# Layer-0 mixer rescheduled: the fourth GLU tile and its convolution work, the interleaving pattern of the mLSTM phase, and the priorities of gates and cell

A Trainium2 kernel in Tile, reviewed for correctness before it was run.

## The reference

~~~python
import jax
import jax.numpy as jnp
from jax import lax
import numpy as np
D_MODEL = 1024
BATCH = 1
SEQ = 512
DEPTH = 2
GRID_W = 64
CTX_LEN = 256
EPS = 1e-6
CONV_DIM = 512
CONV_WIDTH = 31
MLSTM_HEADS = 4
MLSTM_QK = 64
MLSTM_V = 128
MLSTM_CHUNK = 64
AB_SIZES = (CONV_DIM, CONV_DIM, MLSTM_HEADS * MLSTM_QK, MLSTM_HEADS * MLSTM_QK,
            MLSTM_HEADS * MLSTM_V, MLSTM_HEADS * MLSTM_V, 4 * MLSTM_HEADS)
AB_IN = sum(AB_SIZES)
AB_OUT = CONV_DIM + MLSTM_HEADS * MLSTM_V
MLA_HEADS = 16
MLA_Q_LORA = 512
MLA_KV_LORA = 256
MLA_NOPE = 64
MLA_ROPE = 32
MLA_V = 64
MLA_QK = MLA_NOPE + MLA_ROPE
MLA_IN = MLA_Q_LORA + MLA_KV_LORA + MLA_ROPE
ROPE_BASE = 10000.0
ATTN_BLOCK = 128
FFN_DIM = 2816
FFN_CONV_WIDTH = 3
kernel_name = 'hybrid_conformer_mlstm_mla_prefix_dit'
def _split_cols(a, sizes):
    return jnp.split(a, np.cumsum(sizes)[:-1].tolist(), axis=-1)
def _rms(x):
    xf = x.astype(jnp.float32)
    return (xf * lax.rsqrt(jnp.mean(xf * xf, axis=-1, keepdims=True) + EPS)).astype(x.dtype)
def _layer_norm(x, g, b):
    xf = x.astype(jnp.float32)
    mu = jnp.mean(xf, axis=-1, keepdims=True)
    var = jnp.mean(jnp.square(xf - mu), axis=-1, keepdims=True)
    return ((xf - mu) * lax.rsqrt(var + EPS)).astype(x.dtype) * g + b
def _modulate(x, shift, scale):
    return _rms(x) * (1 + scale) + shift
def _dwconv(x, w, b):
    k, ch = w.shape
    pad = (k - 1) // 2
    y = lax.conv_general_dilated(x, w[:, None, :].astype(x.dtype), (1,), [(pad, k - 1 - pad)],
                                 dimension_numbers=('NWC', 'WIO', 'NWC'), feature_group_count=ch)
    return y + b
def _zero_state(batch):
    return (jnp.zeros((batch, MLSTM_HEADS, MLSTM_V, MLSTM_QK), jnp.float32),
            jnp.zeros((batch, MLSTM_HEADS, MLSTM_QK), jnp.float32),
            jnp.zeros((batch, MLSTM_HEADS), jnp.float32))
def _mlstm_chunkwise(q, k, v, log_i, log_f, state):
    bsz, nh, t, _ = q.shape
    nc = t // MLSTM_CHUNK
    def chunks(a):
        return jnp.moveaxis(a.reshape(bsz, nh, nc, MLSTM_CHUNK, *a.shape[3:]), 2, 0)
    lower = jnp.tril(jnp.ones((MLSTM_CHUNK, MLSTM_CHUNK), bool))
    def step(carry, inp):
        c_mat, n_vec, m = carry
        qj, kj, vj, li, lf = inp
        b = jnp.cumsum(lf, axis=-1)
        log_d = jnp.where(lower, b[..., :, None] - b[..., None, :] + li[..., None, :], -jnp.inf)
        log_inter = b + m[..., None]
        m_row = jnp.maximum(log_inter, jnp.max(log_d, axis=-1))
        s = jnp.einsum('bhid,bhjd->bhij', qj, kj) * jnp.exp(log_d - m_row[..., None])
        inter = jnp.exp(log_inter - m_row)
        num = jnp.einsum('bhij,bhjv->bhiv', s, vj) + inter[..., None] * jnp.einsum('bhvd,bhid->bhiv', c_mat, qj)
        den = jnp.sum(s, axis=-1) + inter * jnp.einsum('bhd,bhid->bhi', n_vec, qj)
        h = num / jnp.maximum(jnp.abs(den), jnp.exp(-m_row))[..., None]
        b_last = b[..., -1]
        log_w = b_last[..., None] - b + li
        m_new = jnp.maximum(b_last + m, jnp.max(log_w, axis=-1))
        w = jnp.exp(log_w - m_new[..., None])
        decay = jnp.exp(b_last + m - m_new)
        c_new = decay[..., None, None] * c_mat + jnp.einsum('bhj,bhjv,bhjd->bhvd', w, vj, kj)
        n_new = decay[..., None] * n_vec + jnp.einsum('bhj,bhjd->bhd', w, kj)
        return (c_new, n_new, m_new), h
    state, h = lax.scan(step, state, (chunks(q), chunks(k), chunks(v), chunks(log_i), chunks(log_f)))
    return jnp.moveaxis(h, 0, 2).reshape(bsz, nh, t, -1), state
def _flip(t):
    return jnp.flip(t, axis=2)
def _ab_project(h, w_in, gate_bias):
    a, g, q, k, v, o, gates = _split_cols(h @ w_in, AB_SIZES)
    def heads(t, d):
        return t.reshape(*t.shape[:2], -1, d).transpose(0, 2, 1, 3).astype(jnp.float32)
    q = heads(q, MLSTM_QK)
    k = heads(k, MLSTM_QK) * (MLSTM_QK ** -0.5)
    v = heads(v, MLSTM_V)
    gates = (gates + gate_bias).astype(jnp.float32).transpose(0, 2, 1)
    ig_f, fg_f, ig_b, fg_b = jnp.split(gates, 4, axis=1)
    fwd = (ig_f, jax.nn.log_sigmoid(fg_f))
    bwd = (ig_b, jax.nn.log_sigmoid(fg_b))
    return a, g, q, k, v, o, fwd, bwd
def _conformer_mlstm_mixer(h_lat, h_ctx, w_in, gate_bias, conv_w, conv_b, ln_g, ln_b,
                           head_gain, w_out, with_ctx_out):
    lat = _ab_project(h_lat, w_in, gate_bias)
    ctx = _ab_project(h_ctx, w_in, gate_bias)
    zero = _zero_state(h_lat.shape[0])
    def scans(p, init_f, init_b):
        _, _, q, k, v, _, fwd, bwd = p
        h_f, st_f = _mlstm_chunkwise(q, k, v, fwd[0], fwd[1], init_f)
        h_b, st_b = _mlstm_chunkwise(_flip(q), _flip(k), _flip(v), _flip(bwd[0]), _flip(bwd[1]), init_b)
        return h_f + _flip(h_b), st_f, st_b
    h_ctx_seq, st_f, st_b = scans(ctx, zero, zero)
    h_lat_seq, _, _ = scans(lat, st_f, st_b)
    def merge(p, h_seq):
        a, g, _, _, _, o, _, _ = p
        u = _dwconv(a * jax.nn.sigmoid(g), conv_w, conv_b)
        u = jax.nn.silu(_layer_norm(u, ln_g, ln_b))
        hm = _rms(h_seq).transpose(0, 2, 1, 3)
        hm = hm.reshape(*hm.shape[:2], -1).astype(o.dtype) * head_gain * jax.nn.sigmoid(o)
        return jnp.concatenate([u, hm], axis=-1) @ w_out
    y_lat = merge(lat, h_lat_seq)
    y_ctx = merge(ctx, h_ctx_seq) if with_ctx_out else None
    return y_lat, y_ctx
def _axial_rope_tables(rows):
    row = jnp.repeat(jnp.arange(rows, dtype=jnp.float32), GRID_W)
    col = jnp.tile(jnp.arange(GRID_W, dtype=jnp.float32), rows)
    half = MLA_ROPE // 2
    inv_freq = ROPE_BASE ** (-jnp.arange(0, half, 2, dtype=jnp.float32) / half)
    ang = jnp.concatenate([row[:, None] * inv_freq, col[:, None] * inv_freq], axis=-1)
    return jnp.cos(ang), jnp.sin(ang)
def _rope_tail(t, cos, sin):
    nope, r = t[..., :MLA_NOPE], t[..., MLA_NOPE:]
    r = r.reshape(*r.shape[:-1], -1, 2)
    c = cos[None, :, None, :].astype(t.dtype)
    s = sin[None, :, None, :].astype(t.dtype)
    r1, r2 = r[..., 0], r[..., 1]
    rot = jnp.stack([r1 * c - r2 * s, r1 * s + r2 * c], axis=-1).reshape(*nope.shape[:-1], MLA_ROPE)
    return jnp.concatenate([nope, rot], axis=-1)
def _block_attention(q, k, v):
    bsz, tq, nh, dk = q.shape
    nb = tq // ATTN_BLOCK
    qb = jnp.moveaxis(q.reshape(bsz, nb, ATTN_BLOCK, nh, dk), 1, 0)
    scale = dk ** -0.5
    def one_block(qi):
        s = jnp.einsum('bqhd,bkhd->bhqk', qi, k).astype(jnp.float32) * scale
        p = jax.nn.softmax(s, axis=-1).astype(v.dtype)
        return jnp.einsum('bhqk,bkhd->bqhd', p, v)
    out = lax.map(one_block, qb)
    return jnp.moveaxis(out, 0, 1).reshape(bsz, tq, nh * v.shape[-1])
def _mla_mixer(h_lat, h_ctx, cos, sin, w_in, q_norm, kv_norm, w_uq, w_ukv, q_gain, k_gain,
               w_out, with_ctx_out):
    def queries(cq, rotate):
        q = (_rms(cq) * q_norm) @ w_uq
        q = _rms(q.reshape(*q.shape[:2], MLA_HEADS, MLA_QK)) * q_gain
        return _rope_tail(q, cos, sin) if rotate else q
    def keys_values(ckv, k_rope, rotate):
        ukv = ((_rms(ckv) * kv_norm) @ w_ukv).reshape(*ckv.shape[:2], MLA_HEADS, MLA_NOPE + MLA_V)
        k_nope, v = ukv[..., :MLA_NOPE], ukv[..., MLA_NOPE:]
        k_rope = jnp.broadcast_to(k_rope[:, :, None, :], (*k_nope.shape[:3], MLA_ROPE))
        k = _rms(jnp.concatenate([k_nope, k_rope], axis=-1)) * k_gain
        return (_rope_tail(k, cos, sin) if rotate else k), v
    cq_l, ckv_l, kr_l = _split_cols(h_lat @ w_in, (MLA_Q_LORA, MLA_KV_LORA, MLA_ROPE))
    ckv_c, kr_c = _split_cols(h_ctx @ w_in[:, MLA_Q_LORA:], (MLA_KV_LORA, MLA_ROPE))
    k_l, v_l = keys_values(ckv_l, kr_l, True)
    k_c, v_c = keys_values(ckv_c, kr_c, False)
    k_all = jnp.concatenate([k_c, k_l], axis=1)
    v_all = jnp.concatenate([v_c, v_l], axis=1)
    y_lat = _block_attention(queries(cq_l, True), k_all, v_all) @ w_out
    y_ctx = None
    if with_ctx_out:
        q_c = queries(h_ctx @ w_in[:, :MLA_Q_LORA], False)
        y_ctx = _block_attention(q_c, k_c, v_c) @ w_out
    return y_lat, y_ctx
def _conv_ffn(h, w_in, conv_w, conv_b, w_out):
    g, val = jnp.split(h @ w_in, 2, axis=-1)
    return (jax.nn.gelu(_dwconv(g, conv_w, conv_b), approximate=True) * val) @ w_out
def setup_inputs(seed: int = 0) -> dict:
    key = jax.random.key(seed)
    ks = iter(jax.random.split(key, 32))
    n_even = (DEPTH + 1) // 2
    n_odd = DEPTH // 2
    f32 = jnp.float32
    def nrm(shape, scale):
        return jax.random.normal(next(ks), shape, f32) * scale
    def gain(shape):
        return 1.0 + nrm(shape, 0.1)
    inp = {}
    inp['x'] = nrm((BATCH, SEQ, D_MODEL), 1.0)
    inp['c'] = nrm((BATCH, D_MODEL), 1.0)
    inp['ctx'] = nrm((BATCH, CTX_LEN, D_MODEL), 1.0)
    inp['c_ctx'] = nrm((D_MODEL,), 1.0)
    inp['ada_w'] = nrm((DEPTH, D_MODEL, 6 * D_MODEL), 0.5 * D_MODEL ** -0.5)
    inp['ada_b'] = nrm((DEPTH, 6 * D_MODEL), 0.02)
    inp['ab_w_in'] = nrm((n_even, D_MODEL, AB_IN), D_MODEL ** -0.5)
    ig = nrm((n_even, 2, 1, MLSTM_HEADS), 0.1)
    fg = jnp.linspace(3.0, 6.0, MLSTM_HEADS, dtype=f32) + nrm((n_even, 2, 1, MLSTM_HEADS), 0.1)
    inp['ab_gate_bias'] = jnp.concatenate([ig, fg], axis=2).reshape(n_even, 4 * MLSTM_HEADS)
    inp['ab_conv_w'] = nrm((n_even, CONV_WIDTH, CONV_DIM), CONV_WIDTH ** -0.5)
    inp['ab_conv_b'] = nrm((n_even, CONV_DIM), 0.02)
    inp['ab_ln_g'] = gain((n_even, CONV_DIM))
    inp['ab_ln_b'] = nrm((n_even, CONV_DIM), 0.02)
    inp['ab_head_gain'] = gain((n_even, MLSTM_HEADS * MLSTM_V))
    inp['ab_w_out'] = nrm((n_even, AB_OUT, D_MODEL), AB_OUT ** -0.5)
    inp['mla_w_in'] = nrm((n_odd, D_MODEL, MLA_IN), D_MODEL ** -0.5)
    inp['mla_q_norm'] = gain((n_odd, MLA_Q_LORA))
    inp['mla_kv_norm'] = gain((n_odd, MLA_KV_LORA))
    inp['mla_w_uq'] = nrm((n_odd, MLA_Q_LORA, MLA_HEADS * MLA_QK), MLA_Q_LORA ** -0.5)
    inp['mla_w_ukv'] = nrm((n_odd, MLA_KV_LORA, MLA_HEADS * (MLA_NOPE + MLA_V)), MLA_KV_LORA ** -0.5)
    inp['mla_q_gain'] = gain((n_odd, MLA_QK))
    inp['mla_k_gain'] = gain((n_odd, MLA_QK))
    inp['mla_w_out'] = nrm((n_odd, MLA_HEADS * MLA_V, D_MODEL), (MLA_HEADS * MLA_V) ** -0.5)
    inp['ffn_w_in'] = nrm((DEPTH, D_MODEL, 2 * FFN_DIM), D_MODEL ** -0.5)
    inp['ffn_conv_w'] = nrm((DEPTH, FFN_CONV_WIDTH, FFN_DIM), FFN_CONV_WIDTH ** -0.5)
    inp['ffn_conv_b'] = nrm((DEPTH, FFN_DIM), 0.02)
    inp['ffn_w_out'] = nrm((DEPTH, FFN_DIM, D_MODEL), FFN_DIM ** -0.5)
    return inp
def reference(x, c, ctx, c_ctx, ada_w, ada_b, ab_w_in, ab_gate_bias, ab_conv_w, ab_conv_b,
              ab_ln_g, ab_ln_b, ab_head_gain, ab_w_out, mla_w_in, mla_q_norm, mla_kv_norm,
              mla_w_uq, mla_w_ukv, mla_q_gain, mla_k_gain, mla_w_out, ffn_w_in, ffn_conv_w,
              ffn_conv_b, ffn_w_out):
    rows = x.shape[1] // GRID_W
    cos, sin = _axial_rope_tables(rows)
    xl, xc = x, ctx
    for layer in range(DEPTH):
        last = layer == DEPTH - 1
        j = layer // 2
        mod_l = jnp.split((jax.nn.silu(c) @ ada_w[layer] + ada_b[layer])[:, None, :], 6, axis=-1)
        mod_c = jnp.split(jax.nn.silu(c_ctx) @ ada_w[layer] + ada_b[layer], 6, axis=-1)
        h_lat = _modulate(xl, mod_l[0], mod_l[1])
        h_ctx = _modulate(xc, mod_c[0], mod_c[1])
        if layer % 2 == 0:
            y_lat, y_ctx = _conformer_mlstm_mixer(
                h_lat, h_ctx, ab_w_in[j], ab_gate_bias[j], ab_conv_w[j], ab_conv_b[j],
                ab_ln_g[j], ab_ln_b[j], ab_head_gain[j], ab_w_out[j], not last)
        else:
            y_lat, y_ctx = _mla_mixer(
                h_lat, h_ctx, cos, sin, mla_w_in[j], mla_q_norm[j], mla_kv_norm[j], mla_w_uq[j],
                mla_w_ukv[j], mla_q_gain[j], mla_k_gain[j], mla_w_out[j], not last)
        xl = xl + mod_l[2] * y_lat
        xl = xl + mod_l[5] * _conv_ffn(_modulate(xl, mod_l[3], mod_l[4]), ffn_w_in[layer],
                                       ffn_conv_w[layer], ffn_conv_b[layer], ffn_w_out[layer])
        if not last:
            xc = xc + mod_c[2] * y_ctx
            xc = xc + mod_c[5] * _conv_ffn(_modulate(xc, mod_c[3], mod_c[4]), ffn_w_in[layer],
                                           ffn_conv_w[layer], ffn_conv_b[layer], ffn_w_out[layer])
    return xl
_drawn_inputs = setup_inputs
def setup_inputs(seed=0):
    import zlib
    import numpy as np
    out = dict(_drawn_inputs(seed))
    spreads = {}
    factors = {'ab_conv_b': 8.0,
     'ab_ln_g': 3.12,
     'ab_ln_b': 8.0,
     'ab_head_gain': 4.607,
     'mla_q_norm': 8.0,
     'mla_kv_norm': 8.0,
     'mla_q_gain': 8.0,
     'mla_k_gain': 8.0,
     'ffn_conv_b': 8.0}
    for name, (base, spread) in spreads.items():
        noise = np.random.default_rng([zlib.crc32(name.encode()), seed]).standard_normal(out[name].shape)
        drawn = base * np.exp(spread * noise) if base else spread * noise
        out[name] = jnp.asarray(drawn.astype(out[name].dtype))
    for name, factor in factors.items():
        out[name] = (out[name] * factor).astype(out[name].dtype)
    return out
~~~

## The kernel before

This version passed the check below.

Parts that the change does not touch are left out, as marked.

~~~python
from contextlib import ExitStack
import numpy as np
import concourse.bass as bass
import concourse.tile as tile
from concourse import mybir
from concourse.masks import make_identity
F32 = mybir.dt.float32
F32R = mybir.dt.float32r
I32 = mybir.dt.int32
AF = mybir.ActivationFunctionType
ALU = mybir.AluOpType
AX = mybir.AxisListType
P = 128
D = 1024
KD = D // P
LAT = 512
CTX = 256
T = LAT + CTX
NT = T // P
NTL = LAT // P
LSEG = (0, LAT, 0)
CSEG = (LAT, T, 1)
BOTH = (LSEG, CSEG)
EVEN = ((0, T // 2, 0), (T // 2, T, 0))
HSEG = ((0, LAT // 2, 0), (LAT // 2, LAT, 0))
EPS = 1e-6
CW = 31
PADC = CW // 2
CONVW = PADC + LAT + PADC + CTX + PADC
CONVO = LAT + PADC + CTX
NF = 22
FFN = NF * P
QK = 96
ROPE = 32
NOPE = 64
GRID_W = 64
NEG = -1.0e30
WPRIO = 300
AOS = 5
SLB = 6
PADB = 6
TAP = 8
MH = 2
CPRIO = 100
ADB = 3
PAT0 = 'c' + 'mtttt' * 2 + 'c' + 'mtttt' * 3 + 'omttttmtttt' + 'F' + 'omlmlomlmlo' + 'mlml' * 8
PAT = 'UUUvUfUfUfsUsW'
KO = 3
KVQ = (3,3,1,0)
QQ = (1,1,1,1,1,0,0,0)
HQ = (2,2)
PQ = (0,0,0,0,2,2,2,2)
RPR = 500
NRM = 4
NRF = 3
MTB = 5
KDL = 2
KDN = 1
VB = 3
PTB = 4
SZ0 = [4,4,4,4,6]
SZ1 = [4,4,4,4,3,3]
TLG = 2
AFR = 4
RUNS = (0, 0, 4, 4, 1, 1, 5, 5, 2, 2, 6, 3, 3, 7)
WIDE = {"S": (2, 4)}
MLSTM = {"S": (2, 2), "M": (2, 2)}
VW = P + 1
XW = NT * VW + 2
ORDER = ((4, 5, 0, 1, 2, 3), (5, 4, 3, 2, 1, 0))
ATTN = {"S": (2, 2), "T": (1, 4)}
class Net:
    def __init__(self, tc, d, out, ctx, dump=None):
        self.tc = tc
        self.nc = tc.nc
        self.d = d
        self.out = out
        self.ctx = ctx
        self.dump = dump or (lambda *a: None)
        self.n = 0
        self.bg = []
        self.late = []
        self.rows = {}
        self.lo_eng = tc.nc.vector
    def name(self, s):
        self.n += 1
        return f"{s}_{self.n}"
    def sel_row(self, t):
        i = RUNS.index(t) * 64
        return self.runs[:6, i:i + P]
    def sel_two(self, t):
        i = (RUNS.index(t) + 1) * 64
        return self.runs[:, i:i + P]
    def mm(self, out, lhsT, rhs, start, stop):
        self.nc.tensor.matmul(out, lhsT=lhsT, rhs=rhs, start=start, stop=stop)
    def act(self, out, in_, func=AF.Copy, **kw):
        self.nc.scalar.activation(out, in_, func, **kw)
    def tt(self, out, a, b, op):
        self.nc.vector.tensor_tensor(out, a, b, op=op)
    def stt(self, out, a, s, b, op0, op1, **kw):
        self.nc.vector.scalar_tensor_tensor(out, a, s, b, op0=op0, op1=op1, **kw)
    def psum_pool(self, es, tags):
        self.pp = es.enter_context(self.tc.tile_pool(name=self.name("psum"), bufs=1, space=bass.MemoryType.PSUM))
        self.ptags = tags
    def pt(self, tag, s="ps"):
        banks, bufs = self.ptags[tag]
        return self.pp.tile([P, 512 * banks], F32, tag=tag, bufs=bufs, name=self.name(s))
    def psum(self, s="ps"):
        return self.pt("S", s)
    def psum_even(self, s="ps"):
        return self.psum(s)[:, 512 - T // 2:512 + T // 2]
    def psum1(self, s="ps"):
        return self.pt("T" if "T" in self.ptags else "S", s)
    def step(self, n):
        self.late = [g for g in self.late if next(g, None)]
        while n > 0 and self.bg:
            try:
                n = 0 if next(self.bg[0]) else n - 1
            except StopIteration:
                self.bg.pop(0)
    def flush(self):
        while self.bg or self.late:
            self.step(1000)
    def split(self, src, hi, lo):
        self.act(hi, src)
        self.tt(lo, src, hi.bitcast(F32), ALU.subtract)
    def xtile(self, name, w=T):
        return self.xp.tile([P, XW], F32, tag="x", name=name)[:, :w]
    def weights(self, w, r0, nk, c0, cn, prio=WPRIO):
        n = nk * cn
        with self.tc.high_priority(offset=prio):
            raw = self.wp.tile([P, 1024], F32, tag="wr", name=self.name("wr"))
            hi = self.wp.tile([P, 1024], F32R, tag="wh", name=self.name("wh"))
            lo = self.wp.tile([P, 1024], F32R, tag="wl", name=self.name("wl"))
            rv = raw[:, :n].rearrange("p (k c) -> p k c", k=nk)
            self.nc.sync.dma_start(rv, w[r0 * P:(r0 + nk) * P, c0:c0 + cn].rearrange("(k p) c -> p k c", p=P))
            self.act(hi[:, :n], raw[:, :n])
            self.lo_eng.tensor_tensor(lo[:, :n], raw[:, :n], hi[:, :n].bitcast(F32), op=ALU.subtract)
        return (hi[:, :n].rearrange("p (k c) -> p k c", k=nk), lo[:, :n].rearrange("p (k c) -> p k c", k=nk))
    def proj(self, ps, wt, m0, xs, nk, segs, first=True, last=True, k0=0, mn=P):
        wh, wl = wt
        for k in range(nk):
            xh, xl = xs[k0 + k]
            for j, (w, x) in enumerate(((wh, xh), (wh, xl), (wl, xh))):
                for s, e, _ in EVEN if segs == BOTH else segs:
                    self.mm(ps[:mn, s:e], w[:, k, m0:m0 + mn], x[:, s:e],
                            first and k == 0 and j == 0, last and k == nk - 1 and j == 2)
    def proj_tok(self, ps, wt, w0, wn, xs, t, nk, first=True, last=True, k0=0):
        wh, wl = wt
        for k in range(nk):
            xh, xl = xs[k0 + k]
# ... lines 152 to 154 left out
    def ahead(self, gen, prio):
        while True:
            with self.tc.high_priority(offset=prio):
                if next(gen, self) is self:
                    return
            yield
    def rsqrt(self, out, ss, dim, shape, eng=None):
        a, z = (self.small.tile(shape, F32, tag=n + str(shape), bufs=1, name=self.name(n)) for n in ("ra", "rz"))
# ... lines 163 to 182 left out
    def rstd_split(self, pa, t0, t1, dim, eng=None):
        r2 = self.small.tile([8, P], F32, tag="rsh", bufs=2, name=self.name("rs2"))[:6]
# ... lines 185 to 193 left out
    def norm_rows(self, seg):
        with self.tc.high_priority(offset=RPR):
            self.rows[seg] = self.rstd_rows(self.ss, seg[0] // P, seg[1] // P, D)
    def sumsq(self, x, k, seg, pool, tag, **kw):
# ... lines 198 to 200 left out
        else:
            sq = pool.tile([P, T], F32, tag=tag, name=self.name("sq"), **kw)
# ... lines 203 to 215 left out
    def modulate(self, xs, layer, m_shift, m_scale, segs, hs, pool, tag, pb, ks):
        mc = self.mods[layer]
        for s, e, v, k in [(*g, k) for g in segs for k in ks] if len(segs) == 1 else [(*g, k) for k in ks for g in segs]:
                u = pool.tile([P, T], F32, tag=tag, name=self.name("u"))
# ... lines 220 to 231 left out
    def ada_rows(self, ps):
        rows = self.small.tile([P, 512], F32, tag="arow", bufs=1, name=self.name("arow"))
# ... lines 234 to 240 left out
    def ada_first(self, h, pool):
        w = self.d["ada_w"][0]
        for mod in (1, 0):
            ps = self.psum("pada")
            c0 = mod * D + h * 512
            for k in range(0, KD, 4):
                raw = pool.tile([P, 4, 512], F32, tag="wa", bufs=AFR, name=self.name("wa"))
# ... lines 248 to 251 left out
    def ada_pe(self, layer, mods, pool):
        w = self.d["ada_w"][layer]
        units = [(mod, h) for mod in mods for h in range(2)]
        def load(mod, h):
            raws = [pool.tile([P, 4, 512], F32, tag="wa", bufs=ADB, name=self.name("wa")) for _ in range(2)]
# ... lines 257 to 302 left out
    def ada_bias(self, p2, layer, mod, k1, n):
# ... lines 304 to 307 left out
        if mod in (1, 4):
            tmp = self.small.tile([P, KD, 2], F32, tag="amod", name=self.name("amod"))[:, :n]
# ... lines 310 to 313 left out
    def setup(self):
        nc, tc, d, ctx = self.nc, self.tc, self.d, self.ctx
        cp = self.cp = ctx.enter_context(tc.tile_pool(name="const", bufs=1))
        self.small = ctx.enter_context(tc.tile_pool(name="small", bufs=2))
        self.xp = ctx.enter_context(tc.tile_pool(name="xp", bufs=KD))
        self.wp = ctx.enter_context(tc.tile_pool(name="wp", bufs=3))
        self.dp = ctx.enter_context(tc.tile_pool(name="dram", bufs=1, space=bass.MemoryType.DRAM))
        def ctile(shape, name, dt=F32):
            return cp.tile(shape, dt, name=name)
# ... lines 323 to 344 left out
    def setup_c(self, st, sl):
        nc = self.nc
        def ctile(shape, name, dt=F32):
            return self.cp.tile(shape, dt, name=name)
        pa = self.cols_of(st, 64)
        self.cc = ctile([P, KD, 2], "cc")
        ch, th = (sl.tile([P, T], F32, tag="s", name=n)[:, :16] for n in ("ch", "th"))
# ... lines 352 to 371 left out
    def params_load(self, sl):
        nc, d, rows = self.nc, self.d, self.rows_of
        st = sl.tile([P, T], F32, tag="s", name="params")
# ... lines 375 to 383 left out
        self.gbias = self.cp.tile([P, 1], F32, name="gbias")
# ... lines 385 to 389 left out
    def params(self, st, n):
# ... lines 391 to 394 left out
        par = self.cp.tile([P, 4 * P], F32, name="par")
# ... lines 396 to 407 left out
    def load_x(self, pool, sl):
# ... lines 409 to 413 left out
        st = sl.tile([P, T], F32, tag="s", name="st")
# ... lines 415 to 417 left out
        for t in range(NT):
            toks.append(pool.tile([P, T], F32, tag="h", name=self.name("xtok")))
            nc.sync.dma_start(toks[t], src(t, 0, T))
        for t in range(0, NT, 3):
            rest = pool.tile([P, T], F32, tag="h", name=self.name("xtok"))
# ... lines 423 to 425 left out
        ss = self.small.tile([P, 2, NT], F32, tag="ssx", bufs=1, name="ssx")
        sq = [(j, t) for j in range(2) for t in range(NT)]
        for j, t in sq:
            x = toks[6 + t // 3][:, t % 3 * 256:t % 3 * 256 + 256] if j else toks[t]
            sq = sl.tile([P, T], F32, tag="s", name=self.name("sq"))[:, :x.shape[1]]
            self.act(sq, x, AF.Square, accum_out=ss[:, j, t:t + 1])
        self.setup_c(st, sl)
        r = self.small.tile([P, NT], F32, tag="rsx", bufs=1, name="rsx")
        self.tt(r, ss[:, 0], ss[:, 1], ALU.add)
        self.rsqrt(r, r, D, [P, NT])
        for k in range(KD):
            ps = self.psum("px")
            for t in range(NT):
                x = toks[t][:, k * P:(k + 1) * P] if k < 6 else toks[6 + t // 3][:, (t % 3 * 2 + k - 6) * P:][:, :P]
                nc.tensor.transpose(ps[:, t * P:(t + 1) * P], x, self.ident)
            if k % 2:
                self.act(xs[k], ps[:, :T])
            else:
                nc.vector.tensor_copy(xs[k], ps[:, :T])
        return xs, r
    def mixer0(self, pes):
        nc, tc, d = self.nc, self.tc, self.d
        win = d["ab_w_in"][0]
        segs = both = BOTH
        with ExitStack() as es:
            sl = es.enter_context(tc.tile_pool(name="sl", bufs=SLB))
            pad = es.enter_context(tc.tile_pool(name="pad", bufs=PADB))
            gsm = es.enter_context(tc.tile_pool(name="gsm", bufs=1))
            def slot(s, dt=F32):
                return sl.tile([P, T], dt, tag="s", name=self.name(s))
            def pslot(s, dt=F32):
                return pad.tile([P, 816], dt, tag="p", name=self.name(s))
            hes = ExitStack()
            hpa = hes.enter_context(tc.tile_pool(name="hpa", bufs=8, side="right"))
            with ExitStack() as xes:
                ad = xes.enter_context(tc.tile_pool(name="ad", bufs=1, side="right"))
                xs, rstd = self.load_x(hpa, sl)
                par = self.params_load(sl)
                self.ada_first(0, ad)
                pb = self.psum("pb")
                rows = self.psum("pr")[:6, :P]
                nc.tensor.transpose(rows, rstd, self.ident)
                rx = self.small.tile([8, P], F32, tag="rsh", bufs=2, name="rx")[:6]
                nc.vector.tensor_copy(rx, rows)
                self.rstd_all((rx, 0, NT), pb)
                hs = []
                def normed(ks, pool):
                    hs.extend((pool.tile([P, T], F32R, tag="h", name=self.name("hh")),
                               pool.tile([P, T], F32R, tag="h", name=self.name("hl"))) for k in ks)
                    self.modulate(xs, 0, 0, 1, segs, hs, sl, "s", pb, ks)
                self.ada_first(1, ad)
                self.lo_eng = nc.gpsimd
                w0 = [self.weights(win, 0, KD, c0, P, 0) for c0 in (0, 512)]
                normed(range(4), hpa)
                p0 = self.psum_even("pa"), self.psum_even("pg")
                def glu_first(k0, k1):
                    for k in range(k0, k1):
                        for ps, w in zip(p0, w0):
                            self.proj(ps, tuple(x[:, k:k + 1] for x in w), 0, hs, 1, both, k == 0, k == KD - 1, k)
                g16 = slot("g16")[:, :KD * 16].rearrange("p (k c) -> p k c", k=KD)
                nc.sync.dma_start(g16, win[:, 2560:2576].rearrange("(k p) c -> p k c", p=P))
                glu_first(0, 4)
            hp = hes.enter_context(tc.tile_pool(name="hp", bufs=8, side="right"))
            mp = es.enter_context(tc.tile_pool(name="mp", bufs=1))
            normed(range(4, KD), hp)
            gwh, gwl = self.gate_weights(g16)
            def conv_taps(ct, up, acc):
                self.act(acc[:, :CONVO], up[:, 0:CONVO], AF.Identity, scale=self.convw[:, ct:ct + 1],
                         bias=self.convw[:, 124 + ct:125 + ct])
                for k in range(1, CW):
                    nc.vector.scalar_tensor_tensor(acc[:, :CONVO], up[:, k:k + CONVO], self.convw[:, 4 * k + ct:4 * k + ct + 1],
                                             acc[:, :CONVO], op0=ALU.mult, op1=ALU.add)
                    yield
            accs = []
            def glu(ct):
                if ct == 0:
                    pa, pg = p0
                    glu_first(4, KD)
                    self.params(*par)
                else:
                    pa, pg = self.psum_even("pa"), self.psum_even("pg")
                    for ps, c0 in ((pa, 0), (pg, 512)):
                        self.proj(ps, self.weights(win, 0, KD, c0 + ct * P, P), 0, hs, KD, both)
                        if c0 == 0:
                            yield
                sg = slot("sg")
                self.act(sg, pg[:, :T], AF.Tanh, scale=0.5)
                up = pslot("up")
                nc.gpsimd.memset(up[:, 0:PADC], 0.0)
                nc.gpsimd.memset(up[:, PADC + LAT:2 * PADC + LAT], 0.0)
                nc.gpsimd.memset(up[:, 2 * PADC + T:CONVW], 0.0)
                self.stt(up[:, PADC:PADC + LAT], sg[:, :LAT], 1.0, pa[:, :LAT], ALU.add, ALU.mult)
                self.stt(up[:, 2 * PADC + LAT:2 * PADC + T], sg[:, LAT:T], 1.0, pa[:, LAT:T], ALU.add, ALU.mult)
                acc = pslot("acc")
                accs.append(acc)
                self.bg.append(conv_taps(ct, up, acc))
            for _ in glu(0):
                pass
            xd = self.dp.tile([KD, P, T], F32, name="xd")
            for k in range(KD):
                nc.sync.dma_start(xd[k], xs[k])
            self.step(TAP)
            pgt = self.psum_even("pgt")
            self.proj(pgt, (gwh, gwl), 0, hs, KD, both, mn=100)
            self.step(TAP)
            gg = self.gates(pgt, gsm, slot)
            next(gg)
            for _ in glu(1):
                self.step(TAP)
            self.step(TAP)
            q, k = self.qkproj(win, hs)
            for _ in glu(2):
                self.step(TAP)
            self.step(TAP)
            v1 = self.vproj(win, hs)
            G = next(gg)
            pes.close()
            pes = ExitStack()
            self.psum_pool(pes, MLSTM)
            so = mp.tile([P, 4, T], F32, name="so")
            def gate_o():
                for m in range(4):
                    w = self.weights(win, 0, KD, 2048 + m * P, P)
                    ps = self.psum_even("po")
                    self.proj(ps, w, 0, hs, KD, both)
                    self.act(so[:, m], ps[:, :T], AF.Tanh, scale=0.5)
                    yield
            cell = self.mlstm(G, q, k, v1, so, mp)
            ln = self.layer_norm(accs, uh := [], slot, pslot)
            cell = self.ahead(cell, CPRIO)
            gens = {"c": [glu(3)], "o": [gate_o()], "m": [cell], "l": [ln]}
            def run(kind):
                while gens[kind]:
                    if next(gens[kind][0], self) is not self:
                        return
                    gens[kind].pop(0)
                    if kind == "c":
                        return
            for o in PAT0:
                if o == "t":
                    self.step(1)
                elif o == "F":
                    self.flush()
                else:
                    run(o)
            while gens["l"]:
                run("l")
            hes.close()
            with ExitStack() as oes:
                oa = oes.enter_context(tc.tile_pool(name="oa", bufs=1, side="right"))
                for _ in self.ada_pe(0, (2, 3, 4), oa):
                    run("m")
            ob = es.enter_context(tc.tile_pool(name="ob", bufs=1, side="right"))
            wout = d["ab_w_out"][0]
            pss = []
            for m in range(MH):
                w = self.weights(wout, 0, 4, m * P, P)
                pss.append(self.psum_even("pab"))
                self.proj(pss[m], w, 0, uh, 4, both, last=False)
            while gens["m"]:
                run("m")
            hm = []
            for h in range(4):
                hi = ob.tile([P, T], F32R, name=self.name("hmh"))
                gain = self.hgain[:, h:h + 1]
                self.act(hi, so[:, h], AF.Copy, scale=gain)
                lo = ob.tile([P, T], F32R, name=self.name("hml"))
                self.stt(lo, so[:, h], gain, hi.bitcast(F32), ALU.mult, ALU.subtract)
                hm.append((hi, lo))
            xs = []
            for k in range(KD):
                xs.append(self.xtile(f"xr{k}"))
                nc.gpsimd.dma_start(xs[k], xd[k])
            ins = uh + hm
            def otile(n, b, dt=F32):
                return ob.tile([P, T], dt, tag=n, bufs=b, name=self.name(n))
            self.bg.extend(self.ada_gemv(0, m, 2, otile, 512) for m in (5,))
            for m in range(KD - KDL):
                k0 = 4 if m < MH else 0
                w = self.weights(wout, k0, KD - k0, m * P, P)
                ps = pss[m] if m < MH else self.pt("MS"[m // 2 % 2], "pab")[:, 512 - T // 2:512 + T // 2]
                self.proj(ps, w, 0, ins, KD - k0, both, first=not k0, k0=k0)
                self.residual(xs[m], ps, 0, 2, m, both)
                for seg in both:
                    self.sumsq(xs[m], m, seg, ob, "sq", bufs=2)
                self.step(AOS)
            ws = {m: self.weights(wout, 0, KD, m * P, P) for m in range(KD - KDL, KD)}
            for seg in both:
                for m, w in ws.items():
                    if seg is CSEG and m == KD - KDN:
                        self.norm_rows(LSEG)
                    ps = self.psum("pab")
                    self.proj(ps, w, 0, ins, KD, (seg,))
                    self.residual(xs[m], ps, 0, 2, m, (seg,))
                    self.sumsq(xs[m], m, seg, ob, "sq", bufs=2)
            self.flush()
            self.lo_eng = nc.vector
            pes.close()
        return xs
    def gate_weights(self, g16):
        nc = self.nc
        gwh = self.wp.tile([P, 1024], F32R, tag="wh", name="gwh")
        gwl = self.wp.tile([P, 1024], F32R, tag="wl", name="gwl")
        nc.gpsimd.memset(gwh.bitcast(F32)[:, :800], 0.0)
        nc.gpsimd.memset(gwl.bitcast(F32)[:, :800], 0.0)
        gwh = gwh[:, :800].rearrange("p (k c) -> p k c", k=KD)
        gwl = gwl[:, :800].rearrange("p (k c) -> p k c", k=KD)
        for i, p0 in enumerate((0, 64, 32, 96)):
            self.split(g16[:, :, 4 * i:4 * i + 4], gwh[:, :, p0:p0 + 4], gwl[:, :, p0:p0 + 4])
        return gwh, gwl
    def qkproj(self, win, hs):
        out = [None] * 4
        for m in (0, 2, 1, 3):
            w = self.weights(win, 0, KD, 1024 + m * P, P)
            ps = self.psum_even("pqk")
            self.proj(ps, w, 0, hs, KD, BOTH)
            out[m] = self.xtile(self.name("qk"))
            self.act(out[m], ps[:, :T], AF.Copy, scale=1.0 if m < 2 else 0.125)
            self.step(TAP)
        return out[:2], out[2:]
    def vproj(self, win, hs):
        nc = self.nc
        vs = [self.xtile(self.name("v1"), NT * VW) for _ in range(4)]
        for x in vs:
            nc.gpsimd.memset(x.rearrange("p (n c) -> p n c", c=VW)[:, :, P:], 1.0)
        def v1(pr, t):
            return vs[2 * pr + t // 3][:, t % 3 * 2 * VW:][:, :2 * VW]
        pst = [self.psum(f"pv{i}") for i in range(3)]
        for c in range(4):
            w = self.weights(win, 2 * c, 2, 1536, 512)
            for t in range(NT):
                self.proj_tok(pst[t // 2][:, (t % 2) * 512:(t % 2) * 512 + 512], w, 0, 512, hs, t, 2,
                              c == 0, c == 3, 2 * c)
            self.step(TAP)
        for t in range(NT):
            for pr in range(2):
# ... lines 662 to 664 left out
    def gates(self, pgt, gsm, slot):
        nc = self.nc
        R = 36
# ... lines 668 to 671 left out
        def cells(s):
            x = gsm.tile([R, NT], F32, name=s)
# ... lines 674 to 676 left out
        fgb = self.small.tile([R, 1], F32, tag="fgb", name="fgb")
# ... lines 678 to 721 left out
        ad = self.dp.tile([2, NT, 4, P], F32, name="ad")
# ... lines 723 to 734 left out
        dd = self.dp.tile([2, 4, NT], F32, name="dd")
        qd = self.dp.tile([2, 4, T], F32, name="qd")
        dcol = gsm.tile([P, 2, 2, NT], F32, name="dcol")
# ... lines 738 to 748 left out
        cc, wc, em = (gsm.tile([P, NT, 2, 4], F32, name=n) for n in ("ccol", "wcol", "em"))
# ... lines 750 to 754 left out
    def layer_norm(self, accs, uh, slot, pslot):
        nc = self.nc
        regs = ((0, LAT, 0), (LAT, T, PADC))
        def eng(ct):
            return nc.gpsimd if ct < 2 else nc.vector
        s1 = pslot("s1")
        self.tt(s1[:, :CONVO], accs[0][:, :CONVO], accs[1][:, :CONVO], ALU.add)
# ... lines 762 to 769 left out
        yield
        for ct in range(4):
            a = accs[ct]
            for s, e, o in regs:
                eng(ct).tensor_tensor(a[:, s:e], s1[:, s:e], a[:, s + o:e + o], op=ALU.add)
            yield
            sq = slot("lsq")
            self.act(sq[:, :T], a[:, :T], AF.Square)
            if ct == 0:
                pa = self.psum1("pr")
            self.sum_rows(pa, sq, 0, NT, ct == 0, ct == 3)
        rows = self.rstd_split(pa, 0, NT, 512)
        yield
# ... lines 783 to 785 left out
        yield
        for ct in range(4):
            a = accs[ct][:, :T]
            eng(ct).tensor_tensor(a, a, rs[:, :T], op=ALU.mult)
            yield
            t = slot("th")
            self.act(t, a, AF.Tanh, scale=self.lng[:, ct:ct + 1], bias=self.lnb[:, ct:ct + 1])
            eng(ct).tensor_scalar(a, a, self.lng[:, ct:ct + 1], self.lnb[:, ct:ct + 1], op0=ALU.mult, op1=ALU.add)
            yield
            self.stt(a, t, 1.0, a, ALU.add, ALU.mult)
            hi, lo = slot("uh", F32R), pslot("ul", F32R)[:, :T]
            uh.append((hi, lo))
            self.act(hi, a)
            eng(ct).tensor_tensor(lo, a, hi.bitcast(F32), op=ALU.subtract)
            yield
    def mlstm(self, G, q, k, v1, so, mp):
# ... lines 802 to 804 left out
        cb = mp.tile([P, 5, 2, W2], F32, name="cb")
        cf = mp.tile([P, 2, W2], F32, name="cf")
# ... lines 807 to 810 left out
        def update(i, t, old, new):
# ... lines 812 to 814 left out
            kw = mp.tile([P, 4, 64], F32, tag="kw", bufs=1, name=self.name("kw"))
# ... lines 816 to 832 left out
        def finish(t0, hu, ss):
            r = self.small.tile([P, 8], F32, tag="hr", bufs=2, name=self.name("hr"))
# ... lines 835 to 848 left out
        for s, t in enumerate(ORDER[0]):
            sb = ORDER[1].index(t)
            ex = [mp.tile([P, 4, P], F32, tag="ex", bufs=3, name=self.name("ex")) for _ in range(2)]
# ... lines 852 to 858 left out
            ib = mp.tile([P, 2, 2, P], F32, tag="ib", bufs=2, name=self.name("ib"))
# ... lines 860 to 874 left out
            if s % 2 == 0:
                hu = []
                ss = self.small.tile([P, 8], F32, tag="hss", bufs=2, name=self.name("hss"))
            j = s % 2
            hu.append(mp.tile([P, 4, P], F32, tag="hu", bufs=3, name=self.name("hu")))
            for pr in range(2):
# ... lines 881 to 888 left out
                dr = self.small.tile([P, 2, 2], F32, tag="dr", name=self.name("dr"))
# ... lines 890 to 892 left out
                for b in range(2):
# ... lines 894 to 896 left out
                    jk = mp.tile([P, P], F32, tag="jk", bufs=1, name=self.name("jk"))
# ... lines 898 to 908 left out
    def ffn(self, layer, xs, segs, nsegs, tail=None, gemv=()):
# ... lines 910 to 913 left out
        with ExitStack() as es:
            hp = es.enter_context(tc.tile_pool(name="fh", bufs=16))
            hid = es.enter_context(tc.tile_pool(name="hid", bufs=12))
            tp = es.enter_context(tc.tile_pool(name="ft", bufs=5))
            gp = es.enter_context(tc.tile_pool(name="gp", bufs=1))
            self.psum_pool(es, WIDE)
            hs = [(hp.tile([P, n], F32R, tag="h", name=self.name("fh")),
                   hp.tile([P, n], F32R, tag="h", name=self.name("fl"))) for k in range(KD)]
            self.norm_mod(xs, layer, 3, 4, nsegs, hs, tp, "t")
            if gemv:
                cc = gp.tile([P, KD * 2], F32, name="cc2")
# ... lines 925 to 927 left out
            self.bg.extend(self.ada_gemv(*a, lambda n, b, dt=F32: gp.tile([P, D], dt, tag=n, bufs=b, name=self.name(n)), D) for a in gemv)
# ... lines 929 to 943 left out
            def inner(f, pg=None, pv=None):
# ... lines 945 to 951 left out
                t = tp.tile([P, T], F32, tag="t", name=self.name("ft"))
# ... lines 953 to 958 left out
                hh = hid.tile([P, n], F32R, tag="hd", name=self.name("hh"))
                hl = hid.tile([P, n], F32R, tag="hd", name=self.name("hl"))
# ... lines 961 to 967 left out
            for c, sz in enumerate(sizes):
                while f < min(starts[c + 1] + 1, NF):
                    tiles.append(inner(f))
                    f += 1
                    self.step(4)
                f0 = starts[c]
                if c == len(sizes) - 1 and tail is None:
# ... lines 975 to 985 left out
                for m in range(KD):
# ... lines 987 to 991 left out
                    if tail is not None and c == len(sizes) - 1 and m >= TLG:
                        tail(m - TLG, tp)
                    self.step(1)
            if tail is not None:
                for m in range(KD - TLG, KD):
                    tail(m, tp)
            self.flush()
    def mixer1(self, xs):
# ... lines 1000 to 1002 left out
        with ExitStack() as es:
            self.psum_pool(es, ATTN)
            ap = es.enter_context(tc.tile_pool(name="ap", bufs=1))
            cqs = [(ap.tile([P, LAT], F32R, name=self.name("cqh")), ap.tile([P, LAT], F32R, name=self.name("cql")))
                   for _ in range(4)]
            kvs = [(ap.tile([P, T], F32R, name=self.name("kvh")), ap.tile([P, T], F32R, name=self.name("kvl")))
                   for _ in range(2)]
            krr = ap.tile([P, NT, ROPE], F32, name="krr")
            ssr = ap.tile([P, NT], F32, name="ssr")
            with ExitStack() as hes:
                hp = hes.enter_context(tc.tile_pool(name="mh", bufs=16))
                tp = hes.enter_context(tc.tile_pool(name="mt", bufs=MTB))
                tb = self.rope_tables(ap, tp)
                def tmp(s):
                    return tp.tile([P, T], F32, tag="t", name=self.name(s))
                hs = [(hp.tile([P, T], F32R, tag="h", name=self.name("mh")),
                       hp.tile([P, T], F32R, tag="h", name=self.name("ml"))) for k in range(KD)]
# ... lines 1020 to 1022 left out
                for m in range(4):
# ... lines 1024 to 1030 left out
                    cf = tp.tile([P, LAT], F32, tag="cqf", bufs=4, name=self.name("cqf"))
# ... lines 1032 to 1053 left out
                ss = self.small.tile([P, NT], F32, tag="sskv", name="sskv")
                for t in range(NT):
                    src = pst[t][:, :288]
                    kv = tp.tile([P, 288], F32, tag="kvt", bufs=6, name=self.name("kvt"))
                    self.act(kv, src)
                    sq = tp.tile([P, 288], F32, tag="kvsq", bufs=2, name=self.name("kvsq"))
# ... lines 1060 to 1062 left out
                rk = self.small.tile([P, NT], F32, tag="rskv", bufs=1, name="rskv")
# ... lines 1064 to 1087 left out
    def rope_tables(self, ap, tp):
        nc, d = self.nc, self.d
        cs = tp.tile([P, 2, NTL, ROPE], F32, name="cs")
        nc.scalar.dma_start(cs, d["rope"].rearrange("s (t p) r -> p s t r", p=P))
        tb = {}
        for nm in "qk":
            g = ap.tile([P, ROPE], F32, name=f"g{nm}")
            nc.scalar.dma_start(g, d[f"mla_{nm}_gain"][0:1, NOPE:QK].partition_broadcast(P))
            c = ap.tile([P, NTL, ROPE], F32, name=f"c{nm}")
            s = ap.tile([P, NTL, ROPE], F32, name=f"s{nm}")
# ... lines 1098 to 1103 left out
    def rope(self, out, r, c, s, nh):
        tmp = self.small.tile([P, 4, ROPE], F32, tag="rope", name=self.name("rope"))
# ... lines 1106 to 1118 left out
    def query_tile(self, ap):
        return ap.tile([P, NTL, 4, QK], F32, tag="qt", bufs=2, name=self.name("qt"))
    def prep_q(self, g, qt, cqs, tb, wuq, sq, rot, eng):
        wq = [self.weights(wuq, 2 * i, 2, g * 384, 384) for i in range(2)]
        ss = self.small.tile([P, NTL, 4], F32, tag="ssq", bufs=1, name=self.name("ssq"))
# ... lines 1124 to 1131 left out
        r = self.small.tile([P, NTL, 4], F32, tag="rq", bufs=1, name=self.name("rq"))
# ... lines 1133 to 1145 left out
    def attention(self, es, ap, qt0, xs, cqs, kvs, krr, ssr, tb, wuq, wukv, wout):
        nc, tc = self.nc, self.tc
        tk = es.enter_context(tc.tile_pool(name="tk", bufs=1))
        qts, kts, vts, heads, prob, pts, outs, ohl, sums = {}, {}, {}, {}, {}, {}, {}, {}, {}
        def shares(pr):
            rs = self.small.tile([P, 8], F32, tag="rsm", bufs=2, name=self.name("rsm"))
# ... lines 1152 to 1154 left out
            r = self.small.tile([8, P], F32, tag="rsh", bufs=2, name=self.name("rsh"))
            self.act(r, ps[:8, :P])
            return r
        def sq():
            return tk.tile([P, 4, QK], F32, tag="sq", bufs=1, name=self.name("sq"))
# ... lines 1160 to 1163 left out
        def prep_kv(p):
            wk = self.weights(wukv, 0, 2, p * 256, 256)
            kt = kts[p] = tk.tile([P, NT, 2, QK], F32, tag="kt", bufs=2, name=self.name("kt"))
            vt = vts[p] = tk.tile([P, NT, 2, P], F32R, tag="v", bufs=VB, name=self.name("v"))
            ss = self.small.tile([P, NT, 2], F32, tag="ssk", bufs=1, name=self.name("ssk"))
# ... lines 1169 to 1181 left out
            r = self.small.tile([P, NT, 2], F32, tag="rk", bufs=1, name=self.name("rk"))
# ... lines 1183 to 1189 left out
        def prep_head(h):
            qh = tk.tile([QK, LAT], F32R, tag="qTh", bufs=2, name=self.name("qTh"))
            ql = tk.tile([QK, LAT], F32R, tag="qTl", bufs=2, name=self.name("qTl"))
            kh = tk.tile([QK, T], F32R, tag="kTh", bufs=2, name=self.name("kTh"))
            kl = tk.tile([QK, T], F32R, tag="kTl", bufs=2, name=self.name("kTl"))
# ... lines 1195 to 1206 left out
        def scores(i):
# ... lines 1208 to 1210 left out
            if i % 4 == 0:
                sums[h // 2] = self.small.tile([P, 8], F32, tag="sm", bufs=3, name=self.name("sm"))
            for t in (2 * u, 2 * u + 1):
# ... lines 1214 to 1217 left out
                nb = self.small.tile([P, 1], F32, tag="nb", bufs=4, name=self.name("nb"))
                nc.vector.tensor_reduce(nb, ps[:, :T], axis=AX.X, op=ALU.max, negate=True)
                pe = tk.tile([P, T], F32, tag="pe", bufs=4, name=self.name("pe"))
# ... lines 1221 to 1223 left out
        def flip(i):
            pts[i] = []
            for j in range(0, NT, 2):
# ... lines 1227 to 1231 left out
                hl = [tk.tile([P, 2, 256], F32R, tag=n, bufs=PTB, name=self.name(n)) for n in ("pth", "ptl")]
# ... lines 1233 to 1235 left out
        def values(i):
# ... lines 1237 to 1251 left out
            if i % 4 == 3:
                oh = tk.tile([P, LAT], F32R, tag="oh", bufs=2, name=self.name("oh"))
                ol = tk.tile([P, LAT], F32R, tag="ol", bufs=2, name=self.name("ol"))
# ... lines 1255 to 1286 left out
        def take(gen, n):
            for _ in range(n):
                next(gen, None)
        qts[0] = qt0
        for _ in prep_kv(0):
            pass
        share, live = {}, {}
        for i in range(-KO, -1):
            if i == -KO:
                live["kv"] = prep_kv(1)
            for _ in range(KVQ[i + KO]):
                next(live["kv"])
        for _ in prep_head(0):
            pass
        for i in range(-1, 33):
# ... lines 1302 to 1322 left out
            def fill(n):
                for _ in range(min(n, len(order))):
                    k = order.pop(0)
                    if k == "p":
                        self.step(1)
                    else:
                        next(live.get(k, iter(())), None)
            for o in PAT:
                if o == "U":
# ... lines 1332 to 1337 left out
                else:
                    next(core[o], None)
            if i >= 0 and i % 4 == 3:
                share[i // 4] = shares(i // 4)
        self.flush()
        self.lo_eng = nc.vector
    def run(self):
# ... lines 1345 to 1355 left out
        def tail(m, tp):
# ... lines 1357 to 1359 left out
            y = tp.tile([P, LAT], F32, tag="t", name=self.name("y"))
# ... lines 1361 to 1364 left out
def build(tc, d, out, dump=None):
    with ExitStack() as ctx:
        Net(tc, d, out, ctx, dump).run()
_INS = ['x', 'c', 'ctx', 'c_ctx', 'ada_w', 'ada_b', 'ab_w_in', 'ab_gate_bias', 'ab_conv_w', 'ab_conv_b',
        'ab_ln_g', 'ab_ln_b', 'ab_head_gain', 'ab_w_out', 'mla_w_in', 'mla_q_norm', 'mla_kv_norm', 'mla_w_uq',
        'mla_w_ukv', 'mla_q_gain', 'mla_k_gain', 'mla_w_out', 'ffn_w_in', 'ffn_conv_w', 'ffn_conv_b', 'ffn_w_out']
def rope_table():
# ... lines 1372 to 1374 left out
    col = np.tile(np.arange(GRID_W, dtype=np.float32), rows)
# ... lines 1376 to 1379 left out
def kernel(**inputs):
# ... lines 1381 to 1384 left out
    for name in _INS + ["rope"]:
        a = rope_table() if name == "rope" else np.ascontiguousarray(inputs[name])
        arrays[f"in_{name}_dram"] = a
        d[name] = nc.dram_tensor(f"in_{name}_dram", a.shape, mybir.dt.from_np(a.dtype), kind="ExternalInput").ap()
    out = nc.dram_tensor("out_0_dram", (1, LAT, D), F32, kind="ExternalOutput").ap()
    with tile.TileContext(nc) as tc:
        build(tc, d, out)
    r = run_bass_kernel_spmd(nc, [arrays], core_ids=[0])
    return r.results[0]["out_0_dram"]
~~~

## The change

The change issues all four GLU tiles before the value projection, so that the depthwise-convolution taps run as background work under the projections. The mLSTM phase then interleaves only output-gate, cell and layer-norm steps, without tap slots. The recurrent cell's priority rises from 100 to 400 and the first half of the gate computation gets an offset of 200, so that the serial recurrence starts earlier and is not held back by bulk work.

~~~diff
--- before.py
+++ after.py
@@ -40,11 +40,12 @@
 SLB = 6
 PADB = 6
 TAP = 8
 MH = 2
-CPRIO = 100
+CPRIO = 400
 ADB = 3
-PAT0 = 'c' + 'mtttt' * 2 + 'c' + 'mtttt' * 3 + 'omttttmtttt' + 'F' + 'omlmlomlmlo' + 'mlml' * 8
+GPRIO = 200
+PAT0 = 'ommm' * 3 + 'omlmlmlml' + 'mlml' * 8
 PAT = 'UUUvUfUfUfsUsW'
 KO = 3
 KVQ = (3,3,1,0)
 QQ = (1,1,1,1,1,0,0,0)
@@ -528,16 +529,18 @@
             pgt = self.psum_even("pgt")
             self.proj(pgt, (gwh, gwl), 0, hs, KD, both, mn=100)
             self.step(TAP)
             gg = self.gates(pgt, gsm, slot)
-            next(gg)
+            with tc.high_priority(offset=GPRIO):
+                next(gg)
             for _ in glu(1):
                 self.step(TAP)
             self.step(TAP)
             q, k = self.qkproj(win, hs)
-            for _ in glu(2):
+            for ct in (2, 3):
+                for _ in glu(ct):
+                    self.step(TAP)
                 self.step(TAP)
-            self.step(TAP)
             v1 = self.vproj(win, hs)
             G = next(gg)
             pes.close()
             pes = ExitStack()
@@ -552,9 +555,9 @@
                     yield
             cell = self.mlstm(G, q, k, v1, so, mp)
             ln = self.layer_norm(accs, uh := [], slot, pslot)
             cell = self.ahead(cell, CPRIO)
-            gens = {"c": [glu(3)], "o": [gate_o()], "m": [cell], "l": [ln]}
+            gens = {"o": [gate_o()], "m": [cell], "l": [ln]}
             def run(kind):
                 while gens[kind]:
                     if next(gens[kind][0], self) is not self:
                         return
~~~

## The check

The check is the build for the chip, then a run in the instruction-level simulator with its race detector on. The run must end, and the outputs must be finite and agree with the reference within bounds. The ways it can end:

A. it passes
B. a data race: two accesses to the same memory (SBUF, PSUM or DRAM) that nothing orders, a PSUM bank conflict among them
C. a semaphore race: a wait that different increments can meet, or an increment or clear that is not ordered with a wait and can change what the wait sees
D. deadlock or hang: instructions wait on each other for ever, whether the build finds the cycle, the simulator stops, or the run times out
E. NaN or inf turns up in an output or on the way
F. wrong values: finite, but they differ from the reference by more than the check allows
G. a read of memory that was never written or still holds another tile's data, or an access out of bounds
H. the build refuses the kernel: no space, an operand or instruction that the hardware rules do not allow, or a check of the builder such as low-precision accumulation
I. the chip stops the program with an error

## The review, before the run

**Least trusted: the convolution taps against layer_norm.** `conv_taps` is a lazy generator. A tap becomes an instruction only when `step` or `flush` advances it. Each tile yields for `k in range(1, CW)`, which is 30 taps, and the first `next` also emits the `self.act` that initialises `acc`. Tile tracks dependencies between instructions in the order the code creates them, so a tap created after its reader is not waited for.

The old pattern emitted 20 taps of tile 3 through `t`. Its `F` called `self.flush()` before the first `l`. The new `PAT0` has neither letter, so every tap must be issued before the pattern starts.

Counting `step(TAP)` with TAP = 8:
- After `glu(0)`: tile 0 at 8. After `pgt`: 16. At the yield of `glu(1)`: 24. After `glu(1)`: tile 0 done, tile 1 at 2.
- The four steps in `qkproj` take tile 1 to 10, 18, 26 and 30. The last step loses 4 of its 8 because `bg` is empty.
- At the yield of `glu(2)`, `bg` is empty and all 8 are lost. Tile 2 is appended only when that generator ends.
- After `glu(2)`: tile 2 at 8. At the yield of `glu(3)`: 16. After `glu(3)`: 24.
- The four steps in `vproj`: tile 2 done and tile 3 at 2, then 10, 18 and 26.

Sixteen steps offer 128 slots for 120 taps, but 12 slots fall on an empty list. Only 116 taps are issued. Taps k = 27..30 of tile 3 remain in `self.bg`. Extra steps inside the first half of `gates` would not help, because tiles 2 and 3 need 60 and get 7 × 8 = 56. No `step` or `flush` is visible in the `vproj` tail, the second half of `gates`, `mlstm` or `layer_norm`.

`layer_norm` sums the `accs` and centres them in place (`eng(ct).tensor_tensor(a[:, s:e], s1[:, s:e], ...)`). For channels 384..511 it does so without the last four taps. The generator yields 22 times and `PAT0` has 20 `l`, so the `while gens["l"]` loop right behind the pattern finishes it. The leftover taps come out only at `self.step(AOS)` in the output projection, where they write an `acc` that nobody reads again.

About 4/31 of the convolution variance is missing in a quarter of the channels. That is an error of roughly 36 % of their size, and it also shifts the mean and variance of nearly every token. It enters the residual through `ab_w_out`, which is far above rounding.

**Slots of the pad pool.** The leftover taps keep `up3` and `acc3` alive past layer norm. With PADB = 6, acc0..3, `up3` and `s1` fill the pool. If `rs` (in lines left out) comes from `slot`, `ul0` takes the slot of `s1`, `ul1..3` take those of acc0..2, and it fits. If `rs` or a second sum comes from `pslot`, or `rs` reuses `s1`, a later tile of the tag may find no slot. The taps that would free `up3` and `acc3` come after layer norm, so if no other slot of the tag comes free, the build would report a deadlock. This is the main rival outcome.

**Checked and found safe.**
- Pad slots while `glu(3)` runs early: acc0..2, `up2`, `up3` and acc3 make exactly 6.
- `so`: four `o` are still issued, the fourth after 9 `m` instead of 11, so it is written no later than before.
- PSUM: `glu(3)` moves ahead of `pes.close()` and its two tiles are consumed before `vproj` asks for three. During the `pr` accumulation fewer `S` tiles compete than before.
- The `xp` tiles for q, k and v keep their order and count.
- `GPRIO` and `CPRIO` change only scheduling priority. Data dependencies and the first-write order within a tag stay.
- Removing `"c"` from `gens` is consistent, since no `c` remains in `PAT0`.
- No unwritten memory: `acc` is initialised by its `act`, and the partial sums are finite.

Chances: A 5, B 1, C 0, D 32, E 1, F 58, G 2, H 1, I 0.

Forecast: F.

## The result

The version gave wrong values.

~~~text
output 0 (1, 512, 1024): relative error 4.002e-01 (under 2e-2 is asked for); farthest at (0, 230, 161): 5.859142303466797 for -10.712146759033203
~~~

## The repair

A later version passed the same check. Against the failing version:

~~~diff
--- before.py
+++ after.py
@@ -38,19 +38,19 @@
 WPRIO = 300
 AOS = 5
 SLB = 6
 PADB = 6
 TAP = 8
 MH = 2
 CPRIO = 400
 ADB = 3
 GPRIO = 200
-PAT0 = 'ommm' * 3 + 'omlmlmlml' + 'mlml' * 8
+PAT0 = 'F' + 'ommm' * 3 + 'omlmlmlml' + 'mlml' * 8
 PAT = 'UUUvUfUfUfsUsW'
 KO = 3
 KVQ = (3,3,1,0)
 QQ = (1,1,1,1,1,0,0,0)
 HQ = (2,2)
 PQ = (0,0,0,0,2,2,2,2)
 RPR = 500
 NRM = 4
 NRF = 3
~~~

## Why

**The fault.** The convolution taps are a lazy generator appended by `self.bg.append(conv_taps(ct, up, acc))`. A tap becomes an instruction only when `step` or `flush` calls `next` on it. `layer_norm` reads the `accs` tiles directly, and no printed line of it drives that list. So every tap of a tile must have been issued before the `l` of `PAT0` that first reads its `acc`.

The old pattern ensured this. After its second `c` finished `glu(3)`, twenty `t` each issued one tap of the last tile. Then `F` ran `self.flush()`, which issued the other ten before any `l`. The new `PAT0 = 'ommm' * 3 + 'omlmlmlml' + 'mlml' * 8` has neither `t` nor `F`, so only the `step(TAP)` calls ahead of the pattern remain.

**The count.** Each tile yields for `k in range(1, CW)`, which is 30 taps, so four tiles need 120. Over the printed lines there are 16 calls of `step(TAP)`:
- one after `glu(0)` and one after the gate projection;
- two around `glu(1)` and four in `qkproj`;
- two each around `glu(2)` and `glu(3)`;
- four in `vproj`.

That makes 128 slots, but a slot spent on an empty list is lost. The last `qkproj` step finds only 4 taps left and loses 4. The step at the yield of `glu(2)` loses all 8, because tile 2 is appended only when that generator ends. So 116 taps are issued. Tile 2 goes 8, 16, 24, then 30 in the first `vproj` step. Tile 3 goes 2, 10, 18, 26. Taps k = 27 to 30 of tile 3 stay in `self.bg`.

**How the message comes about.** `layer_norm` then sums, centres, scales and activates `accs[3]`, so channels 384 to 511 lack four of their 31 taps in both segments. Its statistics are per token over 512 channels, so all channels shift a little as well. The leftover taps are created only after `layer_norm`, at the latest by the `self.step(AOS)` calls and the `self.flush()` in the output projection, too late to change `uh`.

Tile orders accesses to the same tile by the order in which the code creates them, so the late taps follow the reads cleanly. Every byte was written and every access was ordered. No detector had anything to report, and only the comparison failed, at 4.002e-01 against 2e-2.

**The repair.** It adds one letter: `PAT0 = 'F' + 'ommm' * 3 + ...`. `F` calls `flush`, which drains `bg` (and `late`) before the first `o`. The body of `ln` starts only at its first `l`, so all taps now precede its reads. This is a cure: the missing additions are made before the sum, and no bound or check was loosened.

The repaired version keeps `CPRIO = 400`, `GPRIO = 200`, the early `glu(3)` and the `gens` without `"c"`, and it passes. Those lines are therefore not wrong in themselves. The early `glu(3)` lets the taps of tile 3 start before the pattern, but the steps that follow it do not finish them.

**What is not settled.** Left-out lines might call `step` too, so the exact number of missing taps rests on the printed calls. The size 0.400 is not derived. The direct loss looks smaller than that: four taps of 31 in a quarter of the convolution channels. The later layers probably enlarge it. The gains `mla_q_gain` and `mla_k_gain` are scaled by 8, which makes the attention scores large and the softmax sensitive to small changes. No run shows that step.

## On a chip

Yes. The program itself asks for the taps after the layer norm has read the accumulator, so a chip would execute that order faithfully and give the same kind of wrong values without an error. This rests on the kernel's code; no chip run is shown.

## The review in hindsight

The review named the cause and the right letter. The step that decided it was counting `step(TAP)` calls as slots against the taps they could actually reach. The total alone, 128 slots for 120 taps, looks sufficient. Following the list tile by tile showed 12 slots spent on an empty `self.bg`, because `glu(2)` appends its generator only at its end. The review also noted that a tap created after its reader is not waited for and that the leftover taps write an `acc` that nobody reads again. It gave a data race a chance of 1.

It gave 32 to a deadlock over the pad slots, since part of that lifetime lies in left-out lines. The run built and finished, so the slots sufficed. The review predicted an error far above rounding without a figure for the output, and the evidence still gives none by derivation.

## What to carry to other kernels

When background work is a generator advanced in small quotas, removing or moving a drain can change which instructions exist before a reader. Count the quota calls one by one, and count as lost every slot that falls while the list is empty, instead of comparing totals. Automatic dependency tracking makes a reader wait for the writers created before it, so a producer issued after its consumer can give wrong values with no race and, where the tile was already written once, no unwritten read. Check that a drain of that work stands, in the order in which the code runs, ahead of the consumer's first read and after the last append, as the leading `F` of the repaired pattern does.
